# A change to a kernel

A Trainium2 kernel in Tile for eight cores. Each change is traced through the code before it is run; then its result is given, and at the end why.

## The inputs

From the reference program:

~~~python
D_MODEL = 2048
BATCH = 1
SEQ = 512
DEPTH = 1
S5_WIDTH = D_MODEL // 4
S5_GROUP = 16
S5_GROUPS = S5_WIDTH // S5_GROUP
S5_STATE = 64
S5_DT_MIN = 1e-3
S5_DT_MAX = 1e-1
POOL_WIDTH = D_MODEL // 4
POOL_WINDOWS = (2, 4, 8, 16)
POOL_NGROUPS = len(POOL_WINDOWS)
POOL_GROUP = POOL_WIDTH // POOL_NGROUPS
GLA_HEADS = 4
GLA_V_WIDTH = D_MODEL // 2
GLA_K_WIDTH = GLA_V_WIDTH // 2
GLA_DK = GLA_K_WIDTH // GLA_HEADS
GLA_DV = GLA_V_WIDTH // GLA_HEADS
GLA_GATE_RANK = 16
GLA_TAU = 16.0
GLA_CHUNK = 64
MIX_WIDTH = S5_WIDTH + POOL_WIDTH + GLA_V_WIDTH
IN_SPLITS = (S5_WIDTH, POOL_WIDTH, GLA_K_WIDTH, GLA_K_WIDTH, GLA_V_WIDTH, GLA_GATE_RANK, GLA_V_WIDTH)
IN_WIDTH = sum(IN_SPLITS)
D_FF = 5632
CONV_WIDTH = 3
PLE_DIM = 256
EPS = 1e-6
kernel_name = "hymba_s5_pool_gla_hybrid"
~~~

The reference program's inputs, by name, type and shape, before any split over the cores:

~~~text
x: bfloat16 [1, 512, 2048]
p: bfloat16 [1, 1, 512, 256]
norm_mix_w: bfloat16 [1, 2048]
w_in: bfloat16 [1, 2048, 4112]
s5_a_re: bfloat16 [1, 32, 64]
s5_a_im: bfloat16 [1, 32, 64]
s5_log_dt: bfloat16 [1, 32]
s5_b_re: bfloat16 [1, 32, 64, 16]
s5_b_im: bfloat16 [1, 32, 64, 16]
s5_c_re: bfloat16 [1, 32, 16, 64]
s5_c_im: bfloat16 [1, 32, 16, 64]
s5_d: bfloat16 [1, 512]
s5_w_glu: bfloat16 [1, 512, 512]
s5_b_glu: bfloat16 [1, 512]
pool_w: bfloat16 [1, 4, 128, 128]
pool_scale: bfloat16 [1, 512]
gla_w_a2: bfloat16 [1, 16, 512]
gla_b_a: bfloat16 [1, 512]
gla_norm_w: bfloat16 [1, 256]
w_out: bfloat16 [1, 2048, 2048]
norm_ffn_w: bfloat16 [1, 2048]
w_up: bfloat16 [1, 2048, 11264]
conv_w: bfloat16 [1, 3, 5632]
conv_b: bfloat16 [1, 5632]
w_down: bfloat16 [1, 5632, 2048]
norm_ple_w: bfloat16 [1, 2048]
w_ple: bfloat16 [1, 256, 2048]
w_pg: bfloat16 [1, 2048, 2048]
final_norm_w: bfloat16 [2048]
~~~

## The kernel

This version passes the check below. Parts that the changes do not touch are left out, as marked.

~~~python
import math
import ml_dtypes
import numpy as np
import concourse.bass as bass
from concourse import mybir
ALL = ("core_a", "core_b", "hbm")
HEAD = ("core_a", "core_b")
GROUPS = [list(range(8))]
BF = mybir.dt.bfloat16
F32 = mybir.dt.float32
I32 = mybir.dt.int32
U16 = mybir.dt.uint16
AF = mybir.ActivationFunctionType
ALU = mybir.AluOpType
AX = mybir.AxisListType
EPS = 1e-6
D = 2048
FF = 704
def input_shard_spec():
    return {
        "s5_a_re": (None, ALL, None),
        "s5_a_im": (None, ALL, None),
# ... lines 23 to 43 left out
def _bf(a):
    return np.ascontiguousarray(a, dtype=np.float32).astype(ml_dtypes.bfloat16)
def _constants():
# ... lines 47 to 69 left out
    c["cf"] = np.concatenate([np.tile(mult, (128, 1)), sg, -0.5 * one, math.pi / 2 * one], axis=1)
# ... lines 71 to 80 left out
NM = 81
def kernel(tc, ins, outs):
    nc = tc.nc
    V, A, P, T = nc.vector, nc.scalar, nc.gpsimd, nc.tensor
# ... lines 85 to 92 left out
    S = nc.sync
    LE, TS = "natural_log_exp_and_others", "silu_and_others"
# ... lines 95 to 98 left out
    ):
        def acc(name, shape=(128, 512), dt=F32):
            return pp.tile(list(shape), dt, name=name, tag="acc", bufs=5)
        def mix(name, shape=(128, 512), dt=F32):
            return pp.tile(list(shape), dt, name=name, tag="mix", bufs=3)
        def tmp(name, shape, dt=F32, bufs=1, tag=None):
            return sp.tile(list(shape), dt, name=name, tag=tag or name, bufs=bufs)
        def mm(out, lhsT, rhs, start, stop, **kw):
            return T.matmul(out, lhsT, rhs, start=start, stop=stop, **kw)
        class Exchange:
            def __init__(self, outs):
                self.cm = tc.collective(replica_groups=GROUPS, shared_outs=outs, sems=len(outs))
                self.cc = self.cm.__enter__()
                self.sems = list(self.cc.sems)
            def send(self, out, in_):
                recv = self.sems.pop(0)
                inc = self.cc.remote_dma_broadcast_einops(out, in_, remote_sem=recv, repeat="R p f -> S p R f")
                self.cc.wait_inc(recv, inc, acquire=[out])
                if not self.sems:
                    self.cm.__exit__(None, None, None)
                    current.pop()
        current = []
        def exchange(outs):
            current.append(Exchange(outs))
        def allgather(out, in_):
            if not current:
                exchange([out])
            current[-1].send(out, in_)
        ENG = mybir.EngineType
        with tc.manual_schedule(engines={ENG.PE, ENG.DVE, ENG.Activation, ENG.SP, ENG.Pool}):
            vra = wp.tile([64, 128], BF, name="vra")
            vrb = wp.tile([64, 128], BF, name="vrb")
# ... lines 131 to 133 left out
            xtt = [wp.tile([128, 2, D], BF, name=f"xt{h}", tag=f"M{h}") for h in range(2)]
            xt = [xtt[i // 2][:, i % 2, :] for i in range(4)]
            win = wp.tile([128, 16, 656], BF, name="win", tag="R1")
            wsrc = ins["w_in"][0].rearrange("(k p) n -> p k n", p=128)
            head = pid // 2
            def load_win(dst, off, n, pieces):
                st = 16 // pieces
                for i in range(pieces):
                    ks = slice(st * i, st * i + st)
                    s_ = wsrc[:, ks, bass.ds(off, n)] if not isinstance(off, int) else wsrc[:, ks, off:off + n]
                    S.dma_start(out=win[:, ks, dst:dst + n], in_=s_)
# ... lines 145 to 147 left out
            vrc = wp.tile([4, 128], BF, name="vrc")
            V.memset(vrc[:], 0.0)
            wa2 = wp.tile([16, 128], BF, name="wa2")
            ce = wp.tile([64, 960], BF, name="ce")
            cr = tmp("crep", [64, 512], BF, tag="mmsg", bufs=2)
            cst = wp.tile([128, 896], BF, name="cst")
# ... lines 154 to 173 left out
            def row(r, n, src):
                S.dma_start(out=vrb[r:r + n, 0:src.shape[-1]], in_=src)
            row(35, 4, ins["pool_scale"][0].rearrange("(k p) -> k p", p=128))
            row(39, 2, ins["norm_ffn_w"][0].rearrange("(k p) -> k p", p=128))
            row(41, 2, ins["norm_ple_w"][0].rearrange("(k p) -> k p", p=128))
# ... lines 179 to 182 left out
            ca = wp.tile([128, 256], BF, name="ca")
            cf = wp.tile([128, 84], F32, name="cf")
# ... lines 185 to 190 left out
            ldt = wp.tile([128, 4], BF, name="ldt")
            X0 = wp.tile([128, 4, 16], BF, name="X0")
            Y0 = wp.tile([128, 4, 16], BF, name="Y0")
            craw = wp.tile([64, 2, 128], BF, name="craw")
# ... lines 195 to 207 left out
            poolc = wp.tile([128, 20], F32, name="poolc")
            P.dma_start(out=poolc[:], in_=dram_pool[bass.ds(pidp, 1), :, :].rearrange("o p f -> (o p) f"))
            wglu = wp.tile([64, 8, 64], BF, name="wglu")
# ... lines 211 to 213 left out
            def wload(out, in_):
                ins = S.dma_start(out=out, in_=in_).ins
                if len(queue) >= depth[0]:
                    tc.add_manual_dep(ins, queue[-depth[0]].name, mybir.DependencyInfo(mybir.DependencyClass.Sync, mybir.DependencyReason.DATA), reason="load depth")
                queue.append(ins)
            plw = wp.tile([128, 4, 128], BF, name="plw")
            wload(out=plw[:], in_=ins["pool_w"][0].rearrange("g c d -> c g d"))
            wo = wp.tile([128, 8, 2, 256], BF, name="wo", tag="WO")
            wosrc = ins["w_out"][0]
            wopool = wp.tile([128, 4, 256], BF, name="wopool", tag="wopool")
# ... lines 224 to 227 left out
            xcol = wp.tile([128, 4, 256], BF, name="xcol")
            wload(out=xcol[:], in_=xin[:, bass.ds(pid * 256, 256)].rearrange("(t p) c -> p t c", p=128))
            fnw = wp.tile([128, 256], BF, name="fnw")
            wload(out=fnw[:], in_=ins["final_norm_w"][:].partition_broadcast(128))
            wup = wp.tile([128, 22528], BF, name="wup")
# ... lines 233 to 248 left out
            ptok = wp.tile([128, 4, 256], BF, name="ptok", tag="ptok")
            wload(out=ptok[:], in_=ins["p"][0, 0].rearrange("(t p) c -> p t c", p=128))
            wple = wp.tile([128, 2, 256], BF, name="wple")
            wload(out=wple[:], in_=ins["w_ple"][0].rearrange("(k p) c -> p k c", p=128))
            def run(*gens):
                live = list(gens)
                while live:
                    for g in list(live):
                        if next(g, "end") == "end":
                            live.remove(g)
            def rsqrt_pool(out, ss, n, inv):
                v = tmp("rq_v", [128, 8], bufs=2)
                V.tensor_scalar(v[:, 0:n], ss, inv, EPS, ALU.mult, ALU.add)
                with tc.high_priority():
                    P.tensor_tensor(out, v[:, 0:n], neghalf.to_broadcast([128, n]), ALU.pow)
            def rsqrt_steps(out, ss, n, inv):
                v = tmp("rn_v", [128, 8])
                V.tensor_scalar(v[:, 0:n], ss, inv, EPS, ALU.mult, ALU.add)
                yield
                i = tmp("rn_i", [128, 8], I32)
                V.tensor_scalar(i[:, 0:n], v[:, 0:n].bitcast(I32), 1, -1, ALU.arith_shift_right, ALU.bitwise_xor)
                yield
                V.tensor_scalar_add_int(i[:, 0:n], i[:, 0:n], 0x5F3759E0)
                yield
                y = i[:, 0:n].bitcast(F32)
                for it in range(2):
                    a = tmp("rn_a", [128, 8], bufs=2)
                    V.scalar_tensor_tensor(a[:, 0:n], y, -0.5, y, ALU.mult, ALU.mult)
                    yield
                    V.tensor_tensor(a[:, 0:n], a[:, 0:n], v[:, 0:n], ALU.mult)
                    yield
                    if it < 1:
                        y2 = tmp("rn_y", [128, 8], bufs=2)
                        o = y2[:, 0:n]
                    else:
                        o = out
                    V.scalar_tensor_tensor(o, a[:, 0:n], 1.5, y, ALU.add, ALU.mult)
                    yield
                    y = o
            def rsqrt_dve(out, ss, n, inv):
                run(rsqrt_steps(out, ss, n, inv))
            ones_f = wp.tile([128, 128], F32, name="ones_f")
            V.memset(ones_f[:], 1.0)
            ones_b = wp.tile([128, 1], BF, name="ones_b")
            V.memset(ones_b[:], 1.0)
            resett = wp.tile([128, 256], F32, name="resett")
# ... lines 295 to 297 left out
            identft = wp.tile([128, 128], F32, name="identft")
            V.tensor_copy(identft[:], ident)
            identf = identft[:]
            def bcast_mm(name, rs):
                ps = mix(name + "_ps")
                for t in range(2):
                    dg = tmp("bc_dg", [128, 128], bufs=2)
                    V.tensor_scalar(dg[:], identf, rs[:, t:t + 1], None, ALU.mult)
                    mm(ps[:, 128 * t:128 * t + 128], ones_f[:], dg[:], True, True)
                return ps
            def bcast_ev(name, ps):
                out = tmp(name, [128, 256], tag={"rshb1": "g_m"}.get(name))
                (V.tensor_copy if name == "rsxb0" else A.copy)(out[:], ps[:, 0:256])
                return out
            def bcast_tokens(name, rs):
                return bcast_ev(name, bcast_mm(name, rs))
            xTT = wp.tile([128, 20, 512], BF, name="xTT", tag="WD")
            xT = [xTT[:, 0:16, 256 * h:256 * h + 256] for h in range(2)]
            xsq = xTT[:, 16:20, :].rearrange("p a b -> p (a b)")
            rsx = [wp.tile([128, 2], F32, name=f"rsx{h}") for h in range(2)]
            ssx = [wp.tile([128, 2], F32, name=f"ssx{h}") for h in range(2)]
            rsxb = {}
            xtp = {}
            def head_of(g, n):
                for _ in range(n):
                    next(g, None)
                    yield
            def square(h, t):
                junk, src = (xsq, xt[t]) if h == 0 else (xT[1][:, 8:16, :], xt[2 + t].rearrange("p (a b) -> p a b", a=8))
                A.activation(junk, src, AF.Square, accum_out=ssx[h][:, t:t + 1])
            def xtrans(h, kgs, ts_):
                for kg in kgs:
                    if (h, kg) not in xtp:
                        xtp[h, kg] = acc(f"xtp{h}_{kg}", [128, 4, 256], BF)
                    for k in range(4):
                        kk = 4 * kg + k
                        for t in ts_:
                            T.transpose(xtp[h, kg][:, k, 128 * t:128 * t + 128], xt[2 * h + t][:, 128 * kk:128 * kk + 128], ident)
            def xevac_v(h, kg, c):
                n = c.stop - c.start
                V.tensor_tensor(xT[h][:, 4 * kg:4 * kg + 4, c], xtp[h, kg][:, :, c], vA[:, 4 * kg:4 * kg + 4].unsqueeze(2).to_broadcast([128, 4, n]), ALU.mult)
            def xevac_p(h, kg):
                P.tensor_tensor(xT[h][:, 4 * kg:4 * kg + 4, :], xtp[h, kg][:], vA[:, 4 * kg:4 * kg + 4].unsqueeze(2).to_broadcast([128, 4, 256]), ALU.mult)
            def xevac_a(h, kg, ks=range(4)):
                for k in ks:
                    A.activation(xT[h][:, 4 * kg + k, :], xtp[h, kg][:, k, :], AF.Copy, scale=vA[:, 4 * kg + k:4 * kg + k + 1])
            vA = wp.tile([128, 64], F32, name="vA")
            vB = wp.tile([128, 64], F32, name="vB")
            vC = wp.tile([128, 4], F32, name="vC")
            S1 = wp.tile([128, 4, 16], BF, name="S1")
            S2 = wp.tile([128, 4, 16], BF, name="S2")
            r8 = wp.tile([128, 4], F32, name="r8")
            sn = wp.tile([128, 4, NM], F32, name="sn")
            cs = wp.tile([128, 4, NM], F32, name="cs")
            gext = wp.tile([128, 4, 15, 16], BF, name="gext")
            gm2 = wp.tile([128, 4, 8, 16], BF, name="gm2")
            q1 = wp.tile([128, 4, 8, 16], BF, name="q1")
            q2 = wp.tile([128, 4, 8, 16], BF, name="q2")
            hT = wp.tile([128, 2, 4, 128], BF, name="hT")
            dvb = wp.tile([64, 1], BF, name="dvb")
            dv = wp.tile([128, 4], F32, name="dv")
            tz = wp.tile([128, 4, 128], BF, name="tz")
            dvid = tmp("dvid", [128, 4, 128], tag="ygg")
            out_t = wp.tile([128, 4, 4, 8, 16], F32, name="outt", tag="M2")
# ... lines 362 to 371 left out
            def bc(ap, n):
                return ap.unsqueeze(2).to_broadcast([128, 4, n])
            def red(dst, src, k):
                V.tensor_scalar(k, src, 1.0 / (2 * math.pi), 12582912.0, ALU.mult, ALU.add)
                V.tensor_scalar(k, k, 12582912.0, None, ALU.subtract)
                V.scalar_tensor_tensor(dst, k, -6.28125, src, ALU.mult, ALU.add)
                V.scalar_tensor_tensor(dst, k, -(2 * math.pi - 6.28125), dst, ALU.mult, ALU.add)
                V.tensor_scalar(dst, dst, 3.1415925, -3.1415925, ALU.min, ALU.max)
            def outer(e, dst, a, pa, b, pb, op):
                sh = [128, 4, 8, 16]
                o = 0 if e is V else 2
                u1, u2 = out_t[:, o], out_t[:, o + 1]
                e.tensor_tensor(u1, a.unsqueeze(2).to_broadcast(sh), pa.unsqueeze(3).to_broadcast(sh), ALU.mult)
                e.tensor_tensor(u2, b.unsqueeze(2).to_broadcast(sh), pb.unsqueeze(3).to_broadcast(sh), ALU.mult)
                e.tensor_tensor(dst, u1, u2, op)
            def late_vec():
                vbps = mix("vbps", [128, 64], BF)
                T.transpose(vbps[:], vrb[:], ident[0:64, 0:64])
                V.tensor_copy(vB[:], vbps[:])
            def rsxb_make(h):
                rsxb[h] = bcast_tokens(f"rsxb{h}", rsx[h])
            cmt = tmp("cmats", [128, 8, 4])
            A1, A2p, A2n = cmt[:, 0, :], cmt[:, 1, :], cmt[:, 2, :]
            NN = cmt[:, 3:5, :]
            P1, P2 = tmp("cP1", [128, 2, 4]), tmp("cP2", [128, 2, 4])
            FF2 = tmp("cF", [128, 2, 4])
            ZZ = tmp("cZ", [128, 2, 4, 16])
            ZS = tmp("cZS", [128, 2, 4, 16])
            XY = tmp("cXY", [128, 2, 4, 16])
# ... lines 401 to 417 left out
            def tables_em():
                e2, em = sm["e2"], sm["em"]
                V.tensor_scalar(e2, em, -1.0, 1.0, ALU.mult, ALU.add)
                V.reciprocal(e2, e2)
                V.scalar_tensor_tensor(em, em, 2.0, e2, ALU.mult, ALU.mult)
                V.tensor_scalar(sm["r1"], em, 1.0, None, ALU.add)
# ... lines 424 to 440 left out
            def tables_r8():
                P.tensor_tensor(r8[:], sm["r1"], sm["r1"], ALU.mult)
                P.tensor_tensor(r8[:], r8[:], r8[:], ALU.mult)
                P.tensor_tensor(r8[:], r8[:], r8[:], ALU.mult)
            def hT_part(i, eng):
                src = (gext, gm2)[i]
                ps = mix(f"gtp{i}", [128, 4, 128], BF)
                for g in range(4):
                    T.transpose(ps[:, g, :], src[:, g, 0:8, :].rearrange("p s c -> p (s c)"), ident)
                (A.copy if eng is A else V.tensor_copy)(hT[:, i, :, :], ps[:])
            def tz_part():
                tps = mix("tps", [128, 4, 128])
                for g in range(4):
                    for t in range(8):
                        mm(tps[:, g, 16 * t:16 * t + 16], gext[:, g, 7 - t:15 - t, :].rearrange("p s c -> p (s c)"), S1[:, g, :], True, True)
                V.tensor_tensor(tz[:], dvid[:], tps[:], ALU.add)
            Sstt = wp.tile([128, 2, 128], F32, name="Sst")
            vst = wp.tile([128, 4, 64], F32, name="vst")
            xc = wp.tile([128, 4, 65], BF, name="xc")
            xs = wp.tile([128, 4, 65], BF, name="xs")
            zp = wp.tile([128, 16 + 512], F32, name="zp")
# ... lines 462 to 465 left out
            hbg = wp.tile([64, 1], F32, name="hbg")
            mg = [wp.tile([128, 8, 516], U16, name=f"mg{h}", tag=f"M{h}") for h in range(2)]
            hg = [wp.tile([128, 2, 8, 258], U16, name=f"hg{h}", tag=("M2", "M0")[h]) for h in range(2)]
            NB = dict(skip_group_check=True)
            pz = {}
            def sp_part(h, k0, k1):
                if k0 == 0:
                    pz["sp", h] = acc(f"psp{h}", [128, 256])
                for k in range(k0, k1):
                    mm(pz["sp", h][:], win[:, k, 384:512], xT[h][:, k, :], k == 0, k == 15)
            def kq_part(h, i, k0=0, k1=16):
                if i == 1 and k0 == 0:
                    pz["kq", h] = acc(f"pkq{h}", [128, 2, 256])
                for k in range(k0, k1):
                    mm(pz["kq", h][:, i, :], win[:, k, 128 * i:128 * i + 128], xT[h][:, k, :], k == 0, k == 15)
            def win_part(h, nm, k0=0, k1=16):
                if nm == "sp":
                    ps = acc(f"psp{h}", [128, 256])
                    for k in range(16):
                        mm(ps[:], win[:, k, 384:512], xT[h][:, k, :], k == 0, k == 15)
                elif nm == "vg":
                    ps = acc(f"pvg{h}", [128, 2, 144]) if k0 == 0 else pz["vg", h]
                    for k in range(k0, k1):
                        for t in range(2):
                            mm(ps[:, t, :], xT[h][:, k, 128 * t:128 * t + 128], win[:, k, 512:656], k == 0 and t == 0, k == 15, **NB)
                elif nm == "kq":
                    ps = acc(f"pkq{h}", [128, 2, 256])
                    for i in (1, 0):
                        for k in range(16):
                            mm(ps[:, i, :], win[:, k, 128 * i:128 * i + 128], xT[h][:, k, :], k == 0, k == 15)
                else:
                    ps = acc(f"pr{h}", [128, 256]) if k0 == 0 else pz["r", h]
                    for k in range(k0, k1):
                        mm(ps[:], win[:, k, 256:384], xT[h][:, k, :], k == 0, k == 15)
                pz[nm, h] = ps
            zt = {}
            ygs = [None, xTT[0:64, 16:20, :].rearrange("p a b -> p (a b)").rearrange("p (r t) -> p r t", r=8)]
            def evac_sp(h):
                ub = tmp("ub", [64, 256], BF, bufs=2)
                V.tensor_tensor(ub[:], pz["sp", h][0:64, :], rsxb[h][0:64, :], ALU.mult)
                V.tensor_tensor(zp[64:128, 16 + 256 * h:272 + 256 * h], pz["sp", h][64:128, :], rsxb[h][64:128, :], ALU.mult)
                zt["ub", h] = ub
            def evac_vg(h):
                glt = tmp("glt", [128, 2, 16], BF, bufs=2)
                vb = tmp("vb", [128, 2, 128], BF, bufs=2)
                for t in range(2):
                    V.tensor_scalar(glt[:, t, :], pz["vg", h][:, t, 128:144], rsx[h][:, t:t + 1], None, ALU.mult)
                for t in range(2):
                    A.activation(vb[:, t, :], pz["vg", h][:, t, 0:128], AF.Copy, scale=rsx[h][:, t:t + 1])
                zt["glt", h], zt["vb", h] = glt, vb
# ... lines 516 to 623 left out
                def fma(out, a, c, b, m, op):
                    if E is V:
                        V.scalar_tensor_tensor(out, a, c, b, m, op)
                    else:
                        u = tmp("p_c", [128, 272], tag="sr")[q_, 0:a.shape[-1]]
                        E.tensor_tensor(u, a, c.to_broadcast([64, a.shape[-1]]), m)
                        E.tensor_tensor(out, u, b, op)
# ... lines 631 to 645 left out
            def gla_k(h):
                eb, en, el = zt["e", h]
                kd = tmp("kd", [128, 256], BF)
                kk = tmp("kk", [128, 256], BF)
                ks = tmp("ks", [128, 256])
                V.tensor_tensor(ks[:], pz["kq", h][:, 1, :], rsxb[h][:], ALU.mult)
                V.tensor_tensor(kk[:], ks[:], el[:], ALU.mult)
                V.tensor_tensor(kd[:], ks[:], en[:], ALU.mult)
                zt["k", h] = (kd, kk)
                yield
                kps = mix(f"kps{h}", [128, 2, 128], BF)
                for t in range(2):
                    T.transpose(kps[:, t, :], kk[:, 128 * t:128 * t + 128], ident)
                yield
                kkT = tmp("kkT", [128, 2, 128], BF)
                A.copy(kkT[:], kps[:])
                zt["kT", h] = kkT
                yield
            def gla_q(h):
                qd = tmp("qd", [128, 256], BF)
                qs = tmp("qs", [128, 256])
                V.tensor_tensor(qs[:], pz["kq", h][:, 0, :], rsxb[h][:], ALU.mult)
                V.scalar_tensor_tensor(qd[:], qs[:], 128.0 ** -0.5, zt["e", h][0][:], ALU.mult, ALU.mult)
                zt["gla", h] = (qd, zt["k", h][0], zt["kT", h])
                yield
            def gla_a(h):
                eb, en, el = zt["e", h]
                qd, kd, kkT = zt["gla", h]
                vb = zt["vb", h]
                vps_ = [mix(f"kvp{h}_{e}", [128, 2, 128]) for e in range(2)]
                for c in range(4):
                    t, o = c // 2, 64 * (c % 2)
                    mm(vps_[c % 2][:, t, :], kkT[o:o + 64, t, :], vb[o:o + 64, t, :], True, True)
                sps = mix(f"sps{h}", [128, 2, 128])
                scT = tmp("scT", [128, 2, 128], BF)
                for t in range(2):
                    mm(sps[:, t, :], kd[:, 128 * t:128 * t + 128], qd[:, 128 * t:128 * t + 128], True, True)
                yield
                zt["sb", h] = []
                for c in range(4):
                    if h + c > 0:
                        sb = tmp("sb", [128, 128], BF, bufs=4)
                        A.copy(sb[:], Sstt[:, c % 2, :])
                        zt["sb", h].append((c, sb))
                    if h == 0 or c < 3:
                        V.scalar_tensor_tensor(Sstt[:, 1 - c % 2, :], Sstt[:, c % 2, :], eb[:, 64 * c + 63:64 * c + 64], vps_[c % 2][:, c // 2, :], ALU.mult, ALU.add)
                    if c == 0:
                        V.tensor_tensor(scT[:], sps[:], gmask.unsqueeze(1).to_broadcast([128, 2, 128]), ALU.mult)
                    yield
                zt["scT", h] = scT
            def gla_silu(h):
                A.activation(zt["sr", h][:], zt["sr", h][:], AF.Silu)
            def gla_r(h):
                sr = tmp("sr", [128, 256])
                V.tensor_tensor(sr[:], pz["r", h][:], rsxb[h][:], ALU.mult)
                zt["sr", h] = sr
            def gla_b(h, msg):
                qd, vb, scT = zt["gla", h][0], zt["vb", h], zt["scT", h]
                ops = mix(f"ops{h}", [128, 256])
                for t in range(2):
                    mm(ops[:, 128 * t:128 * t + 128], vb[:, t, :], scT[:, t, :], t == 0, False, **NB)
                for c, sb in zt["sb", h]:
                    mm(ops[:, 64 * c:64 * c + 64], sb[:], qd[:, 64 * c:64 * c + 64], False, c == 3, **NB)
                osq = tmp("osq", [128, 256], BF)
                A.activation(osq[:], ops[:], AF.Square)
                V.scalar_tensor_tensor(msg[:, 0:256], ops[:], vC[:, 0:1], zt["sr", h][:], ALU.mult, ALU.mult)
                yield
                qps = mix(f"qps{h}", [128, 2])
                for t in range(2):
                    mm(qps[:, t:t + 1], osq[:, 128 * t:128 * t + 128], ones_b[:], True, True)
                V.tensor_copy(msg[:, 512:516].bitcast(F32), qps[:])
                yield
            def glu(h, msg, msgr):
                yg, yh = zt["y", h]
                lup = mix(f"lup{h}", [64, 256])
                for r in range(8):
                    mm(lup[:], wglu[:, r, :], yg[:, r, :], r == 0, r == 7)
                yield
                gt = tmp("gt", [64, 256], tag="ks")
                A.activation(gt[:], lup[:], AF.Tanh, bias=hbg[:], scale=0.5)
                yield
                V.scalar_tensor_tensor(msg[0:64, 256:512], gt[:], 1.0, yh[:], ALU.add, ALU.mult)
                allgather(mg[h][:], msgr[:])
                yield
            def pool_scale():
                P.tensor_tensor(wopool[:], wopool[:], vB[:, 35:39].unsqueeze(2).to_broadcast([128, 4, 256]), ALU.mult)
            plT = wp.tile([128, 4, 128], BF, name="plT")
            def pool_t():
                pps = mix("pps", [128, 4, 128], BF)
                for g in range(4):
                    T.transpose(pps[:, g, :], plw[:, g, :], ident)
                A.copy(plT[:], pps[:])
            def pool_w(r2, eng):
                ps = mix(f"wps{r2}", [128, 2, 256])
                for e in range(2):
                    mm(ps[64:128, e, :], plT[:, r2, 64 * e:64 * e + 64], wopool[:, r2, :], True, True)
                (A.copy if eng is A else V.tensor_copy)(wo[64:128, 2 * r2:2 * r2 + 2, 1, :], ps[64:128, :, :])
            hres = wp.tile([128, 4, 256], F32, name="hres")
            def transpose_out(msg, src, e, wcol, pool=None):
                ps = (pool or mix)("top", [128, 2, 128])
                for c in range(2):
                    T.transpose(ps[:, c, :], src[:, 128 * c:128 * c + 128], identf)
                for c in range(2):
                    V.tensor_scalar(msg[:, 128 * c:128 * c + 128], ps[:, c, :], vB[:, wcol + c:wcol + c + 1], None, ALU.mult)
            def sumsq_into(msg, src, e):
                junk = tmp("junk", [128, 256], BF)
                A.activation(junk[:], src, AF.Square, accum_out=msg[:, 256:258].bitcast(F32))
            wst = {}
            def wout_rh(h):
                G = mg[h][:].bitcast(BF)
                ss = tmp("m_ss", [128, 2, 4])
                part = G[:, :, 512:516].bitcast(F32).rearrange("p (g e) t -> p t g e", e=2)
                V.tensor_tensor(ss[:], part[:, :, :, 0], part[:, :, :, 1], ALU.add)
                rh = tmp("m_rh", [128, 2, 4])
                yield from rsqrt_steps(rh[:].rearrange("p a b -> p (a b)"), ss[:].rearrange("p a b -> p (a b)"), 8, 1.0 / 256)
                wst[h] = rh
                yield
            def wout_mm(h, e):
                G = mg[h][:].bitcast(BF)
                t = 2 * h + e
                tok = lambda c: slice(256 * c + 128 * e, 256 * c + 128 * e + 128)
                pr = mix(f"wor{t}", [128, 256])
                for r in range(8):
                    mm(pr[:], G[:, r, tok(1)], wo[:, r, 1, :], r == 0, r == 7)
                ph = [acc(f"woh{t}_{i}", [128, 2, 256]) for i in range(2)]
                for g in range(4):
                    for r in range(2):
                        mm(ph[g // 2][:, g % 2, :], G[:, 2 * g + r, tok(0)], wo[:, 2 * g + r, 0, :], r == 0, r == 1)
                wst[h, e] = (pr, ph)
# ... lines 775 to 787 left out
            def wout_send(h, e):
                msgr = wst[h, e]
                ht = hres[:, 2 * h + e, :]
                msg = msgr[:].bitcast(BF)
                transpose_out(msg, ht, e, 39)
                allgather(hg[h][:, e, :, :], msgr[:])
            fg0 = wp.tile([128, 3, 8, 512], BF, name="fg0", tag="R1")
# ... lines 795 to 798 left out
            halo = wp.tile([128, 6, 2], F32, name="halo")
            P.memset(halo[:], 0.0)
            def token_rs(G, name, n=2):
                ss = tmp("t_ss", [128, 2], bufs=2)
                V.tensor_reduce(ss[:, 0:n], G[:, :, :, 256:258].bitcast(F32).rearrange("p e r t -> p e (r t)"), AX.X, ALU.add)
                rs = tmp(name, [128, 2], bufs=2)
                rsqrt_pool(rs[:, 0:n], ss[:, 0:n], n, 1.0 / D)
                return rs
            fmt = {}
            rshb = {}
            def up_rs(h):
                rshb["rs", h] = token_rs(hg[h][:].bitcast(BF), "rsh")
            def up_rsb(h):
                rshb[h] = bcast_tokens(f"rshb{h}", rshb["rs", h])
            upps = {}
            def up_mm(h, i, part=None):
                G = hg[h][:].bitcast(BF)
                ps = upps[h, i] if part == 1 else acc(f"up{h}_{i}", [128, 2, 256])
                o = 128 * (i % 2)
                cols = ((o, 256 + o), (o, 256 + o), (0, 256) if i == 4 else (128,))[i // 2]
                for n, c in enumerate(cols):
                    for k in range(16 if part in (None, n) else 0):
                        mm(ps[:, n, :], wupv[i // 2][:, k, c:c + 128], G[:, :, k // 2, 128 * (k % 2):128 * (k % 2) + 128], k == 0, k == 15)
                upps[h, i] = ps
# ... lines 823 to 839 left out
                yield
                V.scalar_tensor_tensor(gc[q, :], gt[q, 1:257], wc[1], gc[q, :], ALU.mult, ALU.add)
                yield
                V.scalar_tensor_tensor(gc[q, :], gt[q, 0:256], wc[0], gc[q, :], ALU.mult, ALU.add)
                yield
                A.activation(gc[q, :], gc[q, :], AF.Silu)
                if h == 0:
                    V.tensor_copy(halo[q, i, :], gt[q, 256:258])
                yield
                V.tensor_tensor(gc[q, :], gc[q, :], rb[q, :], ALU.mult)
                yield
                if i % 2 == 0:
                    fmt[h] = tmp("fm", [128, 512], BF, bufs=2)
                fm = fmt[h]
                o = 256 * (i % 2)
                V.tensor_tensor(fm[q, o:o + 256], val, gc[q, :], ALU.mult)
                if i == 5:
                    V.tensor_copy(fm[64:128, o:o + 256], fm[0:64, o:o + 256])
                if i % 2 == 1:
                    allgather(fg[h][i // 2], fm[:])
            fgt = [wp.tile([128, 4, 256], BF, name=f"fgt{h}", tag=("wopool", "ptok")[h]) for h in range(2)]
            h2g = [wp.tile([128, 2, 8, 258], U16, name=f"h2g{h}", tag=("M1", "M2")[h]) for h in range(2)]
            plps = {}
            pT = wp.tile([128, 2, 512], BF, name="pT")
            def ple_t():
                for k in range(2):
                    ps = mix(f"ptp{k}", [128, 512], BF)
                    for t in range(4):
                        T.transpose(ps[:, 128 * t:128 * t + 128], ptok[:, t, 128 * k:128 * k + 128], ident)
                    A.copy(pT[:, k, :], ps[:])
            dst = {}
            def ple_mm(h):
                plp = mix(f"plp{h}", [128, 2, 256])
                plps[h] = plp
                for e in range(2):
                    t = 2 * h + e
                    for k in range(2):
                        mm(plp[:, e, :], pT[:, k, 128 * t:128 * t + 128], wple[:, k, :], k == 0, k == 1)
            def fgt_copy(h):
                tail = fg[h][2][:, :, 256:512].rearrange("p (m e) t -> p m e t", e=2)
                A.copy(fgt[h][0:64, :, :], tail[0:64, :, 0, :])
                A.copy(fgt[h][64:128, :, :], tail[64:128, :, 1, :])
            def down_mm(h, e, wd, i0=0, i1=6):
                F = fg[h]
                if i0 == 0:
                    dst[h, e] = acc(f"dn{h}_{e}", [128, 256])
                ps = dst[h, e]
                for i in range(i0, i1):
                    for r in range(8 if i < 5 else 4):
                        o = 256 * (i % 2) + 128 * e
                        lhs = F[i // 2][:, r, o:o + 128] if i < 5 else fgt[h][:, r, 128 * e:128 * e + 128]
                        mm(ps[:], lhs, wd[:, 8 * i + r, :], i == 0 and r == 0, i == 5 and r == 3)
            def down_comb(h, e):
                msgr = tmp("hmsg", [128, 258], U16, bufs=3)
                msg = msgr[:].bitcast(BF)
                ht = hres[:, 2 * h + e, :]
                V.tensor_tensor(ht, dst[h, e][:], ht, ALU.add)
                sumsq_into(msg, ht, e)
                dst[h, e] = msgr
            def down_send(h, e):
                msgr = dst[h, e]
                ht = hres[:, 2 * h + e, :]
                transpose_out(msgr[:].bitcast(BF), ht, e, 41, acc)
                allgather(h2g[h][:, e, :, :], msgr[:])
                V.scalar_tensor_tensor(ht, plps[h][:, e, :], 0.5, ht, ALU.mult, ALU.add)
            pgst = {}
            def pg_mm(h, e, wpg, k0=0, k1=16):
                G = h2g[h][:].bitcast(BF)
                ps = acc(f"pg{h}_{e}", [128, 256]) if k0 == 0 else pgst[h, e]
                for k in range(k0, k1):
                    o = 128 * (k % 2)
                    mm(ps[:], G[:, e, k // 2, o:o + 128], wpg[:, k, :], k == 0, k == 15)
                pgst[h, e] = ps
            def pg_rs(h, e):
                rs = token_rs(h2g[h][:, e:e + 1].bitcast(BF), "rsp", 1)
                rs2 = tmp("rsp2", [128, 1], bufs=2)
                V.tensor_scalar(rs2[:], rs[:, 0:1], 0.5, None, ALU.mult)
                pgst["rs", h, e] = rs2
            def pg_chain(h, e):
                t = 2 * h + e
                rs = pgst["rs", h, e]
                g_ = tmp("pg_g", [128, 256], tag=("g_b", "g_el")[e])
                A.activation(g_[:], pgst[h, e][:], AF.Tanh, scale=rs[:, 0:1])
                V.scalar_tensor_tensor(g_[:], plps[h][:, e, :], 0.5, g_[:], ALU.mult, ALU.mult)
                yield
                V.tensor_tensor(g_[:], g_[:], hres[:, t, :], ALU.add)
                yield
                msgr = tmp("omsg", [128, 258], U16, bufs=2)
                msg = msgr[:].bitcast(BF)
                junk = tmp("junk", [128, 256], BF)
                A.activation(junk[:], g_[:], AF.Square, accum_out=msg[:, 256:258].bitcast(F32))
                V.tensor_tensor(msg[:, 0:256], g_[:], fnw[:], ALU.mult)
                allgather(ogv[:, t, :, :], msgr[:])
                yield
            ros = {}
            def pg_fin_rs(t):
                og = ogv[:, t, :, :].bitcast(BF)
                ss = tmp("o_ss", [128, 1], bufs=4)
                V.tensor_reduce(ss[:], og[:, :, 256:258].bitcast(F32).rearrange("p r t -> p (r t)"), AX.X, ALU.add)
                ros[t] = tmp("o_rs", [128, 1], bufs=4)
                rsqrt_pool(ros[t][:], ss[:], 1, 1.0 / D)
            def pg_fin(t, parts=((0, 5, 8),)):
                og = ogv[:, t, :, :].bitcast(BF)
                ot = otv[t]
                ro = ros[t]
                for r0, r1, r2 in parts:
                    V.tensor_scalar(ot[:, r0:r1, :], og[:, r0:r1, 0:256], ro[:, 0:1], None, ALU.mult)
                    A.activation(ot[:, r1:r2, :], og[:, r1:r2, 0:256], AF.Copy, scale=ro[:, 0:1])
                    S.dma_start(out=outs[0][0][128 * t:128 * t + 128, 256 * r0:256 * r2], in_=ot[:, r0:r2, :].rearrange("p r c -> p (r c)"))
            full = slice(0, 256)
            pre, pim = md["pre"], md["pim"]
            xb, yb = XY[:, 0], XY[:, 1]
            A.preload_act_table_set(LE)
            xtrans(0, range(4), (0,))
            square(0, 0)
            V.tensor_copy(vra[32:40, 64:128], vra[32:40, 0:64])
            vaps = mix("vaps", [128, 64], BF)
            T.transpose(vaps[:], vra[:], ident[0:64, 0:64])
            V.tensor_copy(vA[:], vaps[:])
            xtrans(0, range(4), (1,))
            A.activation(sm["dt"], ldt[:], AF.Exp)
            V.tensor_tensor(sm["th"], aim, sm["dt"], ALU.mult)
            V.tensor_tensor(sm["xre"], are, sm["dt"], ALU.mult)
            V.tensor_tensor(md["rp"], mult[:, 0:16].unsqueeze(1).to_broadcast([128, 4, 16]), bc(sm["xre"], 16), ALU.mult)
            square(0, 1)
            A.activation(md["rp"], md["rp"], AF.Exp)
            red(sm["th"], sm["th"], redk4[:])
            xevac_v(0, 0, full)
            rv0 = tmp("rq_v", [128, 8], bufs=2)
            V.tensor_scalar(rv0[:, 0:2], ssx[0][:], 1.0 / D, EPS, ALU.mult, ALU.add)
            P.tensor_tensor(rsx[0][:], rv0[:, 0:2], neghalf.to_broadcast([128, 2]), ALU.pow)
            xevac_a(0, 1)
            xevac_a(0, 2)
            xevac_v(0, 3, full)
            V.tensor_tensor(sn[:], mult.unsqueeze(1).to_broadcast([128, 4, NM]), bc(sm["th"], NM), ALU.mult)
            red(sn[:], sn[:], redk[:])
            A.preload_act_table_set(TS)
            A.activation(sm["em"], sm["xre"], AF.Tanh, scale=0.5)
            A.activation(cs[:], sn[:], AF.Abs)
            A.activation(sn[:], sn[:], AF.Sin)
            A.activation(cs[:], cs[:], AF.Sin, scale=-1.0, bias=hpi)
            A.preload_act_table_set(LE)
            sp_part(0, 0, 16)
            rsxb_ps = bcast_mm("rsxb0", rsx[0])
            tables_pre()
            tables_em()
            tables_r8()
            P.memset(gext[:, :, 8:15, :], 0.0)
            rsxb[0] = bcast_ev("rsxb0", rsxb_ps)
            evac_sp(0)
            msgr0 = tmp("mmsg", [128, 516], U16, bufs=2)
            msg0 = msgr0[:].bitcast(BF)
            g_pool = pooling(0, msg0, P)
            run(head_of(g_pool, 2))
            g_s5 = s5(0)
            win_part(0, "vg", 0, 8)
            next(g_s5)
            next(g_s5)
            win_part(0, "vg", 8, 16)
            cps = mix("cps", [128, 2, 64], BF)
            for i in range(2):
                T.transpose(cps[:, i, :], craw[:, i, :], ident[0:64, 0:64])
            vcps = mix("vcps", [128, 4], BF)
            T.transpose(vcps[:], vrc[:], ident[0:4, 0:4])
            tables_f()
            outer(V, gext[:, :, 0:8, :], xb, pre[:, :, 0:8], yb, pim[:, :, 0:8], ALU.add)
            V.tensor_scalar(S1[:].rearrange("p g c -> p (g c)"), cps[:, 0, :], sgn, None, ALU.mult)
            V.tensor_scalar(S2[:].rearrange("p g c -> p (g c)"), cps[:, 1, :], -1.0, None, ALU.mult)
            V.tensor_copy(vC[:], vcps[:])
            V.tensor_copy(dvb[:], vC[0:64, 3:4])
            outer(P, q1[:], S1[:], pre[:, :, 8:16], S2[:], pim[:, :, 8:16], ALU.add)
            evac_vg(0)
            hT_part(0, A)
            g_gate = gate(0)
            run(head_of(g_gate, 2))
            outer(V, gm2[:], xb, pim[:, :, 0:8], yb, pre[:, :, 0:8], ALU.subtract)
            next(g_gate)
            kq_part(0, 1)
            next(g_gate)
            next(g_gate)
            dps = mix("dps", [128, 4])
            for g in range(4):
                mm(dps[:, g:g + 1], rep[:, g, :], dvb[:], True, True)
            V.tensor_copy(dv[:], dps[:])
            outer(P, q2[:], S2[:], pre[:, :, 8:16], S1[:], pim[:, :, 8:16], ALU.subtract)
            P.tensor_tensor(dvid[:], identf.unsqueeze(1).to_broadcast([128, 4, 128]), dv[:].unsqueeze(2).to_broadcast([128, 4, 128]), ALU.mult)
            hT_part(1, A)
            next(g_s5)
            next(g_gate)
            next(g_s5)
            next(g_s5)
            tz_part()
            V.tensor_scalar(hbg[:], vC[0:64, 2:3], 0.5, None, ALU.mult)
            kq_part(0, 0)
            next(g_s5)
            square(1, 0)
            run(g_gate)
            ygt = tmp("yg", [64, 8, 256], BF, tag="ygg")
            ygs[0] = ygt[:]
            exchange([ygs[0], mg[0][:], hg[0][:, 0], ygs[1], hg[0][:, 1]])
            run(g_pool)
            next(g_s5)
            next(g_s5)
            g_k = gla_k(0)
            next(g_k)
            next(g_s5)
            win_part(0, "r")
            next(g_s5)
            next(g_s5)
            run(head_of(g_k, 2))
            next(g_s5)
            xtrans(1, (0, 1), (0, 1))
            late_vec()
            next(g_s5)
            A.preload_act_table_set(TS)
            run(gla_q(0))
            run(g_s5)
            pool_scale()
            square(1, 1)
            gla_r(0)
            gla_silu(0)
            g_a = gla_a(0)
            next(g_a)
            xtrans(1, (2, 3), (0, 1))
            g_rs = rsqrt_steps(rsx[1][:], ssx[1][:], 2, 1.0 / D)
            run(head_of(g_rs, 2))
            xevac_a(1, 0, (0, 1))
            run(head_of(g_a, 2), head_of(g_rs, 4))
            xevac_a(1, 0, (2,))
            run(head_of(g_a, 1), head_of(g_rs, 2))
            xevac_a(1, 0, (3,))
            run(g_a, g_rs)
            g_glu = glu(0, msg0, msgr0)
            next(g_glu)
            sp_part(1, 0, 4)
            next(g_glu)
            run(gla_b(0, msg0))
            next(g_glu)
            pool_t()
            rsxb_ps = bcast_mm("rsxb1", rsx[1])
            xevac_v(1, 1, full)
            xevac_a(1, 2)
            xevac_v(1, 3, full)
            rsxb[1] = bcast_ev("rsxb1", rsxb_ps)
            A.preload_act_table_set(LE)
            pool_w(0, A)
            sp_part(1, 4, 16)
            evac_sp(1)
            win_part(1, "vg", 0, 8)
            pool_w(1, V)
            msgr1 = tmp("mmsg", [128, 516], U16, bufs=2)
            msg1 = msgr1[:].bitcast(BF)
            run(pooling(1, msg1, P))
            g_s5 = s5(1)
            run(head_of(g_s5, 2))
            pool_w(2, A)
            next(g_s5)
            pool_w(3, A)
            wout_mm(0, 0)
            run(wout_rh(0))
            next(g_s5)
            run(head_of(g_s5, 2))
            next(g_s5)
            wout_mm(0, 1)
            win_part(1, "vg", 8, 16)
            run(wout_comb(0, 0), wout_comb(0, 1), head_of(g_s5, 1))
            kq_part(1, 1)
            wout_send(0, 0)
            wout_send(0, 1)
            evac_vg(1)
            kq_part(1, 0, 0, 8)
            g_gate = gate(1)
            run(head_of(g_s5, 2), head_of(g_gate, 2))
            next(g_s5)
            kq_part(1, 0, 8, 16)
            next(g_gate)
            next(g_gate)
            win_part(1, "r", 0, 8)
            next(g_gate)
            next(g_s5)
            next(g_gate)
            next(g_s5)
            win_part(1, "r", 8, 16)
            run(g_gate, g_s5)
            exchange([mg[1][:], fg[0][0], hg[1][:, 0], hg[1][:, 1], fg[0][1], fg[0][2]])
            up_mm(0, 0, 0)
            run(gla_k(1))
            up_mm(0, 0, 1)
            A.preload_act_table_set(TS)
            run(gla_q(1))
            gla_r(1)
            gla_silu(1)
            g_a = gla_a(1)
            next(g_a)
            up_rs(0)
            run(g_a)
            up_mm(0, 1, 0)
            up_rsb(0)
            g_glu = glu(1, msg1, msgr1)
            next(g_glu)
            next(g_glu)
            run(gla_b(1, msg1))
            next(g_glu)
            up_mm(0, 1, 1)
            wd = wp.tile([128, 44, 256], BF, name="wd", tag="WD")
            dsrc = ins["w_down"][0].rearrange("(r x) c -> r x c", r=8)
            depth[0] = 2
            for i in range(10):
                rs_, o = slice(4 * (i % 2), 4 * (i % 2) + 4), 128 * (i // 2)
                wload(out=wd[:, 4 * i:4 * i + 4, :], in_=dsrc[rs_, o:o + 128, :].rearrange("r p c -> p r c"))
            dtail = dsrc[:, 640:704, :].rearrange("(m e) q c -> e q m c", e=2)
            for e in range(2):
                wload(out=wd[64 * e:64 * e + 64, 40:44, :], in_=dtail[e])
            run(up_ev(0, 0))
            up_mm(0, 2)
            wout_mm(1, 0)
            g_e = up_ev(0, 1)
            run(head_of(g_e, 4))
            run(wout_rh(1), g_e)
            wout_mm(1, 1)
            run(wout_comb(1, 0), wout_comb(1, 1))
            up_mm(0, 3)
            run(up_ev(0, 2))
            wout_send(1, 0)
            wout_send(1, 1)
            up_mm(0, 4)
            run(up_ev(0, 3))
            up_mm(0, 5)
            up_mm(1, 0)
            up_rs(1)
            g_e = up_ev(0, 4)
            run(head_of(g_e, 3))
            up_rsb(1)
            run(g_e)
            wpg = wp.tile([128, 16, 256], BF, name="wpg", tag="WO")
            for c in range(4):
                wload(out=wpg[:, 4 * c:4 * c + 4, :], in_=ins["w_pg"][0][512 * c:512 * c + 512, :].rearrange("(k p) c -> p k c", p=128))
            run(up_ev(0, 5))
            for i in range(1, 6):
                up_mm(1, i)
                run(up_ev(1, i - 1))
                if i == 3:
                    fgt_copy(0)
                    ple_t()
            run(up_ev(1, 5))
            down_mm(0, 0, wd)
            ple_mm(0)
            down_comb(0, 0)
            down_mm(0, 1, wd)
            fin = wp.tile([128, 12352], U16, name="fin", tag="R1")
            ogv = fin[:, 0:8256].rearrange("p (t r c) -> p t r c", t=4, r=8)
            otv = [b_.rearrange("p (r c) -> p r c", r=8) for b_ in (
                fin[:, 8256:10304].bitcast(BF), fin[:, 10304:12352].bitcast(BF), wup[:, 4096:6144], wup[:, 6144:8192])]
            exchange([h2g[0][:, 0], h2g[0][:, 1], h2g[1][:, 0], ogv[:, 0], h2g[1][:, 1], ogv[:, 1], ogv[:, 2], ogv[:, 3]])
            down_send(0, 0)
            fgt_copy(1)
            ple_mm(1)
            down_comb(0, 1)
            down_mm(1, 0, wd, 0, 2)
            down_send(0, 1)
            down_mm(1, 0, wd, 2, 6)
            down_comb(1, 0)
            pg_mm(0, 0, wpg)
            pg_rs(0, 0)
            pg_rs(0, 1)
            down_send(1, 0)
            down_mm(1, 1, wd)
            run(pg_chain(0, 0))
            pg_fin_rs(0)
            down_comb(1, 1)
            pg_mm(0, 1, wpg, 0, 6)
            down_send(1, 1)
            pg_fin(0, ((0, 3, 8),))
            pg_mm(0, 1, wpg, 6, 16)
            pg_rs(1, 0)
            run(pg_chain(0, 1))
            pg_rs(1, 1)
            pg_mm(1, 0, wpg)
            run(pg_chain(1, 0))
            pg_mm(1, 1, wpg)
            run(pg_chain(1, 1))
            pg_fin_rs(1)
            pg_fin_rs(2)
            pg_fin(1)
            pg_fin(2)
            pg_fin_rs(3)
            pg_fin(3, ((0, 3, 4), (4, 7, 8)))
~~~

## The check

Each version is built for the chip and then run in the instruction-level simulator with its race detector on. The run must end, and the outputs must be finite and agree with the reference within bounds. A version can fail by a data race, a semaphore race, a deadlock, NaN or inf, wrong values, a read of memory that it has not written, or a refusal by the build. The simulator fills memory that was never written with NaN and refuses most reads of bytes that still belong to an earlier tile. Tile gives a tile its slot at its first write; tiles of one tag take their slots in the order in which the code first writes them, while other ready work may be reordered; a deadlock over slots is found when the kernel is built.

## Change 1, to the kernel above

~~~diff
--- before.py
+++ after.py
@@ -1037,53 +1037,54 @@
             ygt = tmp("yg", [64, 8, 256], BF, tag="ygg")
             ygs[0] = ygt[:]
             exchange([ygs[0], mg[0][:], hg[0][:, 0], ygs[1], hg[0][:, 1]])
+            next(g_s5)
+            next(g_s5)
+            g_k = gla_k(0)
+            next(g_s5)
+            xtrans(1, (0, 1), (0, 1))
+            next(g_k)
+            next(g_s5)
+            next(g_s5)
+            xevac_v(1, 0, full)
+            run(head_of(g_k, 2))
+            next(g_s5)
+            win_part(0, "r")
+            next(g_s5)
             run(g_pool)
-            next(g_s5)
-            next(g_s5)
-            g_k = gla_k(0)
-            next(g_k)
-            next(g_s5)
-            win_part(0, "r")
-            next(g_s5)
-            next(g_s5)
-            run(head_of(g_k, 2))
-            next(g_s5)
-            xtrans(1, (0, 1), (0, 1))
-            late_vec()
-            next(g_s5)
+            xevac_v(1, 1, full)
             A.preload_act_table_set(TS)
             run(gla_q(0))
             run(g_s5)
-            pool_scale()
             square(1, 1)
             gla_r(0)
             gla_silu(0)
             g_a = gla_a(0)
             next(g_a)
+            sp_part(1, 0, 8)
             xtrans(1, (2, 3), (0, 1))
+            late_vec()
+            pool_scale()
             g_rs = rsqrt_steps(rsx[1][:], ssx[1][:], 2, 1.0 / D)
             run(head_of(g_rs, 2))
-            xevac_a(1, 0, (0, 1))
+            xevac_a(1, 2, (0, 1))
             run(head_of(g_a, 2), head_of(g_rs, 4))
-            xevac_a(1, 0, (2,))
+            xevac_a(1, 2, (2,))
             run(head_of(g_a, 1), head_of(g_rs, 2))
-            xevac_a(1, 0, (3,))
+            xevac_a(1, 2, (3,))
             run(g_a, g_rs)
             g_glu = glu(0, msg0, msgr0)
             next(g_glu)
-            sp_part(1, 0, 4)
+            sp_part(1, 8, 12)
             next(g_glu)
             run(gla_b(0, msg0))
             next(g_glu)
             pool_t()
             rsxb_ps = bcast_mm("rsxb1", rsx[1])
-            xevac_v(1, 1, full)
-            xevac_a(1, 2)
             xevac_v(1, 3, full)
             rsxb[1] = bcast_ev("rsxb1", rsxb_ps)
             A.preload_act_table_set(LE)
             pool_w(0, A)
-            sp_part(1, 4, 16)
+            sp_part(1, 12, 16)
             evac_sp(1)
             win_part(1, "vg", 0, 8)
             pool_w(1, V)
~~~

### Trace

1. The diff, hunk by hunk.
   - `run(g_pool)` moves from just after `exchange(...)` to after the seventh `next(g_s5)`.
   - `g_k = gla_k(0)` and its first step move around the `g_s5` steps. These touch `pz["kq", 0]` (tag acc), `kd`, `kk`, `ks`, and `kps0` (tag mix).
   - `xtrans(1, (0, 1), (0, 1))` moves ahead of `win_part(0, "r")`. It touches `xtp1_0`, `xtp1_1` and `pr0`, all tag acc.
   - New `xevac_v(1, 0, full)` and earlier `xevac_v(1, 1, full)` write `xT[1][:, 0:8, :]`. The old `xevac_a(1, 0, ...)` pieces are removed.
   - `sp_part(1, ...)` is split 0–8, 8–12, 12–16 (`psp1`, tag acc) in place of 0–4, 4–16.
   - `late_vec()` and `pool_scale()` move to after `next(g_a)` and `xtrans(1, (2, 3), ...)`. They touch `vbps` (tag mix), `vB` and `wopool`.
   - `xevac_a(1, 2, ...)` is split 2, 1, 1 between steps of `g_a` and `g_rs`.

2. `run(g_pool)` later. Does something use pooling's result, or its scratch, before it? The printed scratch is `tmp("p_c", [128, 272], tag="sr")`; the other `sr` user, `gla_r(0)`, still comes after `run(g_pool)`. The message `msg0` leaves only in `allgather(mg[h][:], msgr[:])` inside `glu`, later still. The rest of `pooling` is left out, so nothing more can be read there.

3. `g_k` steps. `kps{h}` is first written in the second step. Before: two, one, then two `next(g_s5)`, five in all, precede `head_of(g_k, 2)`. After: two, one, two, again five. The `g_s5` total before `run(g_s5)` is seven both ways. The order of mix tiles between `s5` and `kps0` is therefore unchanged, although `s5` itself is not printed.

4. Acc slots, five in number. Written in order: `xtp0_0..3`, `psp0`, `pvg0`, `pkq0`. By the changed block the `xtp0` tiles, `psp0` (`evac_sp(0)`) and `pvg0` (`evac_vg(0)`) have readers already issued, so only `pkq0` is live.
   - `xtrans(1, (0, 1), ...)`: `pkq0`, `xtp1_0`, `xtp1_1`, three live.
   - `xevac_v(1, 0, full)` frees one; `win_part(0, "r")` adds `pr0`: three.
   - `xevac_v(1, 1, full)`, `gla_q(0)` and `gla_r(0)` free the remaining three.
   - `sp_part(1, 0, 8)` writes `psp1`, then `xtp1_2`, `xtp1_3`: three.
   Five is never exceeded.

5. Does `sp_part(1, 0, 8)` read `xT[1]` before it is written? Chunks 0–3 come from `xevac_v(1, 0, full)`, chunks 4–7 from `xevac_v(1, 1, full)`, both earlier. Chunks 8–11 come from `xevac_a(1, 2, ...)` with pieces (0, 1), (2,), (3,), all issued before `sp_part(1, 8, 12)`. Chunks 12–15 come from `xevac_v(1, 3, full)` before `sp_part(1, 12, 16)`. The split keeps `k == 0` only in the first call and `k == 15` only in the last, and no other matmul writes into the `psp1` tile, so its bits are cleared once.

6. `square(1, t)` uses `xT[1][:, 8:16, :]` as junk. Could it overwrite evacuated data now that evacuation is earlier? The early evacuations cover 0:8 only. `square(1, 1)` is still before `xevac_a(1, 2, (0, 1))`, which writes chunks 8 and 9. Disjoint or in the right order.

7. `late_vec` and `pool_scale` by data. `pool_scale` reads `vB[:, 35:39]` after `late_vec` writes it, and `pool_w(0, A)` reads `wopool` after `pool_scale`. `transpose_out` uses `vB` much later. The data order is sound, and Vector reading PSUM into SBUF is legal.

8. `late_vec` by slots. Tag mix has `bufs=3`. The first `next(g_a)` runs `gla_a(0)` up to its first yield:
   `vps_ = [mix(f"kvp{h}_{e}", [128, 2, 128]) for e in range(2)]`
   `sps = mix(f"sps{h}", [128, 2, 128])`
   Matmuls for c = 0..3 write `kvp0_0`, `kvp0_1`, `kvp0_0`, `kvp0_1`; two more write `sps0`. All three tiles have had their first write, so all three mix slots are taken when `next(g_a)` returns.

9. Which instructions release them? `sps0` is read by `V.tensor_tensor(scT[:], sps[:], ...)` at c = 0. `kvp0_0` is last read by `V.scalar_tensor_tensor(Sstt[...], ..., vps_[c % 2][...])` at c = 2, and `kvp0_1` at c = 3. All sit after the first yield, and that part first runs in `run(head_of(g_a, 2), head_of(g_rs, 4))`, after `late_vec()` in the new code.

10. What does `late_vec()` need? `vbps = mix("vbps", [128, 64], BF)` is the fourth mix tile; `T.transpose(vbps[:], ...)` is its first write and needs a slot. Its reader `V.tensor_copy(vB[:], vbps[:])` is on Vector, issued before every Vector read of step 9. Vector is strict FIFO by the Trainium skill's TensorE page, and `tc.manual_schedule(engines={ENG.PE, ENG.DVE, ...})` names both engines.
    - PE: the transpose waits for the release of `sps0`, `kvp0_0` or `kvp0_1`.
    - Vector: the copy waits for the transpose.
    - Vector: the releasing reads stand behind the copy.
    The cycle closes.

11. Could it open? An escape would need the scheduler to place the `scT` product ahead of the `vB` copy on Vector. With the order of DVE taken from the code there is no such freedom. In the old code `late_vec()` stood before `g_a`, and between `next(g_a)` and `run(g_a, g_rs)` no line took a mix tile: `xtrans` uses acc, `rsqrt_steps` no PSUM. So the old code never asked for a fourth mix slot there. The new position does.

12. Remaining places. After `run(g_a, g_rs)` come `lup0`, `ops0`, `qps0`, `pps`, the `rsxb1` tile and `wps` in their old order. `rsxb_ps` is still read by `bcast_ev` before `pool_w(0, A)`. Nothing new there.

13. Weighing. The moved reads of `xT[1]` and `vB` are all written first, and the acc pool has room. The one fault is the fourth mix tile `vbps` between the writes of `kvp0_0`, `kvp0_1`, `sps0` and the Vector reads that free them. With program order kept on PE and DVE it holds on every schedule and should be met when slots are assigned, at the build. The remaining doubt is whether the builder may move the `scT` product past the blocked copy. The forecast is a deadlock over the mix slots.

Verdict before the run: it deadlocks (chance of passing: 8 in 100).

### Result

The version deadlocked.

~~~text
concourse.bass_interp.DeadlockException: Deadlock detected!
Tile vbps_851 (needed by I-852, InstMatmult from kernel.py::389) is waiting for a slot of tag 'mix' of pool 'ps' (bufs=3); all of that tag's slots are held by kvp0_0_814, kvp0_1_815, sps0_820.
Tile wd_1437 (needed by I-1438, InstDMACopy from kernel.py::215) is waiting for a slot of tag 'WD' of pool 'w' (bufs=1); all of that tag's slots are held by xTT_246.
If the tiles on a line above must be live at the same time, raise bufs= for their tag or give some of them another tag.
Core 0, ins I-853, InstTensorCopy from kernel.py::390 deadlocked waiting for instruction I-852, InstMatmult from kernel.py::389 to complete in instruction I-853
Core 0, ins I-854, InstTensorTensor from kernel.py::731 deadlocked waiting for instruction I-853, InstTensorCopy from kernel.py::390 to complete in instruction I-854
Core 0, ins I-856, InstTensorScalarPtr from kernel.py::266 deadlocked waiting for instruction I-853, InstTensorCopy from kernel.py::390 to start in instruction I-856
Core 0, ins I-858, InstTensorScalarPtr from kernel.py::269 deadlocked waiting for instruction I-856, InstTensorScalarPtr from kernel.py::266 to complete in instruction I-858
Core 0, ins I-861, InstTensorScalarPtr from kernel.py::691 deadlocked waiting for instruction I-858, InstTensorScalarPtr from kernel.py::269 to start in instruction I-861
Core 0, ins I-862, InstTensorTensor from kernel.py::693 deadlocked waiting for instruction I-861, InstTensorScalarPtr from kernel.py::691 to start in instruction I-862
Core 0, ins I-863, InstCustomDveAnt from kernel.py::271 deadlocked waiting for instruction I-858, InstTensorScalarPtr from kernel.py::269 to complete in instruction I-863
Core 0, ins I-863, InstCustomDveAnt from kernel.py::271 deadlocked waiting for instruction I-862, InstTensorTensor from kernel.py::693 to start in instruction I-863
[cut]
~~~

## Trying a fix

Step 10 found it: `vbps_851` (I-852) needs a mix slot while `kvp0_0_814`, `kvp0_1_815` and `sps0_820` hold all three; copy I-853 blocks the reads I-854 and I-861. `late_vec()` must leave that window; after `run(g_a, g_rs)` keeps it late. `gla_a(1)` has no such line.

~~~diff
--- before.py
+++ after.py
@@ -1063,6 +1063,4 @@
             sp_part(1, 0, 8)
             xtrans(1, (2, 3), (0, 1))
-            late_vec()
-            pool_scale()
             g_rs = rsqrt_steps(rsx[1][:], ssx[1][:], 2, 1.0 / D)
             run(head_of(g_rs, 2))
@@ -1073,4 +1071,6 @@
             xevac_a(1, 2, (3,))
             run(g_a, g_rs)
+            late_vec()
+            pool_scale()
             g_glu = glu(0, msg0, msgr0)
             next(g_glu)
~~~

After `run(g_a, g_rs)` every Vector read of `kvp0_0`, `kvp0_1` and `sps0` stands ahead of the `vB` copy, so `vbps` gets a slot and is itself read before `lup0` comes. `wopool` is still scaled before `pool_w(0, A)`. The wait of `wd_1437` on `xTT_246` should go as a consequence. What remains is the unprinted part of `pooling` and `s5`: a scratch tag shared by the late `run(g_pool)`, or a read of `vB`. That risk is moderate. Chance of passing: 83 in 100.

The patched version passed the check.

The run confirms that `late_vec()` and `pool_scale()` behind `run(g_a, g_rs)` remove the deadlock; the patched version was not run on a chip. The patch cures the fault and places both calls behind the last `gla_a(0)` step. "the reads I-854 and I-861" is half wrong: I-854, from line 731, is the `wopool` product of `pool_scale()` and reads no mix tile. I-861 is an `Sstt` update. The moves of `g_pool` and `g_k` were not tested alone.

## Why change 1 failed

A slot is free again only after the last access to its tile, here a read, so when live tiles hold all `bufs` slots, a further tile cannot be first written if every last access that would free one of them stands, on an engine in fixed order, behind that further tile's own read. The rule comes from the code: three slots of tag `mix` and Vector's order taken from the code under `tc.manual_schedule`. The message confirms it. Before the change, `late_vec()` stood ahead of `g_a`, and that alone protected these lines.

On a chip. The build stops while the instructions are being ordered, so no program exists and nothing reaches a chip.

The trace in hindsight. Steps 8 to 10 decided it and hold: three mix tiles written, a fourth requested, and its Vector copy ahead of the reads that free them. The result settles the doubt of steps 11 and 13, since the builder did not move the `scT` product past the blocked copy. Steps 2 and 3 partly rested on left-out `pooling` and `s5` lines; the patched version keeps those moves and passes, which bears them out in the simulator only. The waiting of `wd` on the slot of `xTT` is gone with the fault, so it was downstream. No second fault showed.

To carry over. When a call that takes a tile of a shared tag is moved between the steps of a generator under a fixed engine order, count that tag's tiles already written whose last access is still to come at the new place. If they fill `bufs`, check whether all the accesses that could free one stand behind the moved call's own read on the same engine.
